# A change to a kernel

A Trainium2 kernel in Tile. Each change is traced through the code before it is run; then its result is given, and at the end why.

## The inputs

From the reference program:

~~~python
D_MODEL = 1024
BATCH = 1
SEQ = 1024
DEPTH = 1
CHUNK = 64
MIX_WIDTH = D_MODEL
CONV_CH = MIX_WIDTH // 2
CONV_WIDTH = 31
CONV_GROUPS = 8
HGRN_WIDTH = MIX_WIDTH - CONV_CH
HGRN_HEADS = 4
HGRN_DK = HGRN_WIDTH // HGRN_HEADS
HGRN_DV = HGRN_WIDTH // HGRN_HEADS
IN_COLS = 2 * CONV_CH + 4 * HGRN_WIDTH
D_FF = 4 * D_MODEL
RMS_EPS = 1e-6
GN_EPS = 1e-5
kernel_name = "hymba_conformer_hgrn2_adaln_block"
_first_inputs = setup_inputs
_narrow_inputs = setup_inputs
~~~

The reference program's inputs, by name, type and shape:

~~~text
x: float32 [1, 1024, 1024]
c: float32 [1, 1024]
w_ada: float32 [1, 1024, 6144]
b_ada: float32 [1, 6144]
lb_logits: float32 [2, 512]
g_pre_mix: float32 [1, 1024]
w_in: float32 [1, 1024, 3072]
b_in: float32 [1, 3072]
w_dw: float32 [1, 31, 512]
b_dw: float32 [1, 512]
gn_gain: float32 [1, 512]
gn_bias: float32 [1, 512]
g_hgrn_out: float32 [1, 512]
w_out: float32 [1, 1024, 1024]
g_post_mix: float32 [1, 1024]
g_pre_ffn: float32 [1, 1024]
w_up: float32 [1, 1024, 4096]
w_down: float32 [1, 4096, 1024]
g_post_ffn: float32 [1, 1024]
~~~

## The kernel

This version passes the check below. Parts that the changes do not touch are left out, as marked.

~~~python
from contextlib import ExitStack
import concourse.bass as bass
import concourse.tile as tile
from concourse import mybir
from concourse._compat import with_exitstack
F32 = mybir.dt.float32
F32R = mybir.dt.float32r
U32 = mybir.dt.uint32
BF16 = mybir.dt.bfloat16
AF = mybir.ActivationFunctionType
ALU = mybir.AluOpType
AX = mybir.AxisListType
P = 128
T = 1024
D = 1024
KT = D // P
NT = T // P
TAPS = 31
PADW = TAPS - 1
FF = 4096
NFF = FF // P
GRP = 2
POOL_TAPS = 8
NSLOT = 53
V_C, V_GPM, V_SHM, V_SCM, V_SHF, V_SCF = 0, 8, 16, 24, 32, 40
V_BIN, V_BDW, V_GNG, V_GNB, V_GHG, V_LB0, V_LB1, V_GPF, V_WDW = 48, 72, 76, 80, 84, 88, 92, 96, 104
V_N = V_WDW + 4 * TAPS
MASKED = (1, 2, 4, 8)
M_N = 128 + 64 * len(MASKED)
FIRST = (12, 8, 16)
NEAR = 1.0
MODS_AT = 4
EARLY, LATE = (0, 4, 1, 5, 2, 6), (3, 7)
ORDER = (4, 0, 13, 9, 17, 5, 1, 20, 14, 10, 18, 6, 2, 21, 15, 11, 19, 7, 3, 22, 23)
class Slots:
    def __init__(self, pool, n):
        self.pool, self.free = pool, list(range(n))
    def new(self, dtype=F32):
        return Slot(self, self.free.pop(0), dtype)
    def pair(self):
        return self.new(F32R), self.new(F32R)
class Slot:
    def __init__(self, owner, i, dtype):
        self.owner, self.i = owner, i
        t = owner.pool.tile([P, 1024], dtype, tag=f"s{i}", name=f"s{i}", bufs=1)
        if dtype == F32:
            self.f = t
        else:
            self.r = t
    def release(self):
        self.owner.free.append(self.i)
class Ring:
    def __init__(self, slots, n, dtype=F32):
        self.items = [slots.new(dtype) for _ in range(n)]
        self.k = self.back = 0
    def free(self):
        return self.k - self.back < len(self.items)
    def next(self):
        assert self.free()
        self.k += 1
        return self.items[(self.k - 1) % len(self.items)]
    def give(self, n=1):
        self.back += n
    def release(self):
        assert self.k == self.back
        for s in self.items:
            s.release()
def free_size(ap):
    n = 1
    for d in ap.shape[1:]:
        n *= d
    return n
class Banks:
    def __init__(self, weave, n):
        self.weave, self.n, self.used = weave, n, []
    def free(self):
        return len(self.used) < self.n or self.used[-self.n][1] <= self.weave.now + 0.2
    def take(self, t):
        self.used = self.used[1 - self.n:] + [[t, 1e9]]
        return t
    def done(self, t, key):
        for u in self.used:
            if u[0] is t:
                u[1] = self.weave.t[key]
class Marks:
    def __init__(self, weave):
        self.weave, self.t = weave, {}
    def put(self, name, key):
        self.t[name] = self.weave.t[key]
    def __call__(self, *names):
        return all(n in self.t and self.t[n] <= self.weave.now for n in names)
class Weave:
    def __init__(self):
        self.t = dict(PE=0.0, V=0.0, A=0.0, G=0.0, S=0.0)
        self.sides = []
    @property
    def now(self):
        return self.t["PE"]
    def spend(self, key, us):
        self.t[key] = max(self.t[key], self.now) + us
    def engine(self, eng, key, fixed, per):
        weave = self
        class Timed:
            def __getattr__(self, name):
                op = getattr(eng, name)
                def call(*a, **k):
                    o = a[0] if a else k["out"]
                    weave.spend(key, fixed + per(name) * free_size(o))
                    return op(*a, **k)
                return call
        return Timed()
    def after(self, key, extra=0.15):
        return max(self.t[key], self.now) + extra
    def idle(self, key, backlog):
        return lambda: self.t[key] - self.now < backlog
    def add(self, stream, rank=1):
        self.sides.append([0.0, rank, stream])
        self.sides.sort(key=lambda s: s[1])
        return stream
    def ready(self, due):
        return due() if callable(due) else due <= self.now
    def poll(self):
        progress = True
        while progress:
            progress = False
            for s in list(self.sides):
                if self.ready(s[0]):
                    progress = True
                    try:
                        s[0] = next(s[2])
                        if s[0] is None:
                            s[0] = self.now
                    except StopIteration:
                        self.sides.remove(s)
                    break
    def wait(self, due):
        self.poll()
        while not self.ready(due):
            times = [s[0] for s in self.sides if not callable(s[0])] + ([] if callable(due) else [due])
            times += [self.now + 0.1] * any(callable(d) for d in [due] + [s[0] for s in self.sides])
            times = [x for x in times if x > self.now]
            assert times and self.now < 1e5
            self.t["PE"] = min(times)
            self.poll()
    def run(self, main):
        for due in main:
            if due is None:
                self.poll()
            else:
                self.wait(due)
@with_exitstack
def block_kernel(ctx: ExitStack, tc: tile.TileContext, x, vecs, masks, rows, wada_t, wada_n,
                 win0, win, wout, wup, wdn, out):
    nc = tc.nc
    wv = Weave()
    V = wv.engine(nc.vector, "V", 0.065, lambda n: 1 / 960)
    A = wv.engine(nc.scalar, "A", 0.22, lambda n: 1 / 1400)
    G = wv.engine(nc.gpsimd, "G", 0.1, lambda n: 1 / 1000 if n == "tensor_scalar" else 1 / 460)
    S = wv.engine(nc.sync, "S", 0.0, lambda n: 1.46 / 1024)
    wv.t["S"] = 2.2
    TE = Tensor(nc.tensor, wv)
    after, idle = wv.after, wv.idle
    const = ctx.enter_context(tc.tile_pool(name="const", bufs=1))
    small = ctx.enter_context(tc.tile_pool(name="small", bufs=2))
    big = ctx.enter_context(tc.tile_pool(name="big", bufs=1))
    psum = ctx.enter_context(tc.tile_pool(name="psum", bufs=1, space=bass.MemoryType.PSUM))
    dram = ctx.enter_context(tc.tile_pool(name="dram", bufs=1, space=bass.MemoryType.DRAM))
    ctx.enter_context(tc.manual_schedule())
    slots = Slots(big, NSLOT)
    new, pair = slots.new, slots.pair
    def tiny(name, cols=1):
        return small.tile([P, 8], F32, tag="tiny", name=name, bufs=16)[:, 0:cols]
    def junkt():
        return small.tile([P, 1024], BF16, name="junk", bufs=1)
    def half512(name):
        return small.tile([P, 512], F32, tag="hf", name=name, bufs=2)
    marks = Marks(wv)
    mm = Banks(wv, 2)
    def ps2(name):
        return mm.take(psum.tile([P, 1024], F32, tag="mm", bufs=2, name=name))
    def ps_acc(name):
        return psum.tile([P, 1024], F32, tag="acc", bufs=1, name=name)
    aux = Banks(wv, 2)
    aux_free = aux.free
    def ps1(name):
        return aux.take(psum.tile([P, 512], F32, tag="aux", bufs=2, name=name))
    done1 = aux.done
    H0, H1 = slice(0, 512), slice(512, 1024)
    HALF = (H0, H1)
    def split(src, hi, lo, eng=V):
        A.activation(hi, src, AF.Copy)
        eng.tensor_tensor(lo, src, hi.bitcast(F32), ALU.subtract)
    vec = const.tile([P, V_N], F32, name="vec")
    S.dma_start(vec, vecs)
    msk = const.tile([P, M_N], F32, name="msk")
    ident = msk[:, 0:P]
    eye_u = ident.bitcast(U32)
    lev_u = {h: msk[:, P + 64 * i:P + 64 * (i + 1)].bitcast(U32) for i, h in enumerate(MASKED)}
    ones = const.tile([P, P], F32, name="ones")
    V.memset(ones, 1.0)
    mhalf = const.tile([P, 8], F32, name="mhalf")
    V.memset(mhalf, -0.5)
    c_act = const.tile([P, 8], F32, name="c_act")
    bsc = const.tile([P, 16], F32, name="bsc")
    lbm = const.tile([P, 4], F32, name="lbm")
    le = const.tile([P, 8], F32, name="le")
    lb = const.tile([P, 4], F32, name="lb")
    omlb = const.tile([P, 4], F32, name="omlb")
    gsm = const.tile([P, 8], F32, name="gsm")
    shm = const.tile([P, 8], F32, name="shm")
    gsf = const.tile([P, 8], F32, name="gsf")
    shf = const.tile([P, 8], F32, name="shf")
    def col(i, n=1):
        return vec[:, i:i + n]
    def bcol(j):
        return col(V_BIN + j)
    def consts_a():
        V.tensor_tensor(lbm, col(V_LB0, 4), col(V_LB1, 4), ALU.max)
        V.tensor_tensor(le[:, 0:4], col(V_LB0, 4), lbm, ALU.subtract)
        V.tensor_tensor(le[:, 4:8], col(V_LB1, 4), lbm, ALU.subtract)
        A.activation(le, le, AF.Exp)
        A.activation(c_act, col(V_C, 8), AF.Sigmoid)
        V.tensor_scalar(bsc[:, 0:8], col(V_SCM, 8), 1.0, None, ALU.add)
        V.tensor_scalar(bsc[:, 8:16], col(V_SCF, 8), 1.0, None, ALU.add)
# ... lines 225 to 228 left out
        V.tensor_scalar(omlb, lb, -1.0, 1.0, ALU.mult, ALU.add)
    def rstd_of(ss, n, scale, eps, name, eng=None):
        r = tiny(name, n)
        (eng or V).tensor_scalar(r, ss, scale, eps, ALU.mult, ALU.add)
        nc.gpsimd.tensor_tensor(r, r, mhalf[:, 0:n], ALU.pow)
        wv.spend("G", 0.3 + 0.17 * n)
        return r
    def sumsq(y, name):
        ss = tiny(name + "ss")
        A.activation(junkt(), y, AF.Square, accum_out=ss)
        return ss
    xn = [None] * NT
    def x_load(n):
        xn[n] = new()
        S.dma_start(xn[n].f, x[n * P:(n + 1) * P, :])
        return wv.t["S"]
    def x_norm(n, t):
        yield t + 2.0
        xt = xn[n].f
        ss = sumsq(xt, "ssx")
        yield after("A")
        r = rstd_of(ss, 1, 1.0 / D, 1e-6, "rx", G)
        if n % 2:
            yield after("G")
            V.tensor_scalar(xt, xt, r, None, ALU.mult)
            yield after("V")
        else:
            G.tensor_scalar(xt, xt, r, 0.0, ALU.mult, ALU.add)
            yield after("G")
        x_ready[0] += 1
# ... lines 259 to 263 left out
    def scratch():
        scratches.append(scratches.pop(0))
        return scratches[-1]
    def mod_put(chunk, jj, pm):
        sl = slice(jj * 4, jj * 4 + 4)
        if chunk:
            V.tensor_tensor(gsm[:, sl], pm[:, 0:4], bsc[:, sl], ALU.add)
            V.tensor_tensor(gsm[:, sl], gsm[:, sl], col(V_GPM + jj * 4, 4), ALU.mult)
        else:
            V.tensor_tensor(shm[:, sl], pm[:, 0:4], col(V_SHM + jj * 4, 4), ALU.add)
        mods[chunk, jj] = True
    def mod_block_v(chunk, jj, ring):
        acc = new()
        a = acc.f[:, H0]
# ... lines 278 to 301 left out
        acc.release()
    def mod_block(chunk, jj, ring):
        loads = []
        for kq in range(4):
# ... lines 306 to 330 left out
    def h_halves(k):
        return [tuple(t.r[:, h] for t in hT[k]) for h in HALF]
    def h_evac(ps, hi, lo, sc, bi):
        full = half512("hfull")
        A.activation(full, ps, AF.Identity, bias=bi, scale=sc)
        A.activation(hi, ps, AF.Identity, bias=bi, scale=sc)
        done1(ps, "A")
        V.tensor_tensor(lo, full, hi.bitcast(F32), ALU.subtract)
# ... lines 339 to 343 left out
    def w0_load(k2):
        w0 = w0ring.next().f[:, 0:6 * P]
        S.dma_start(w0, win0[k2])
        return w0, wv.t["S"]
    def first_w(k2, w0, t):
        yield t + 2.0
        for q in range(2):
            k = 2 * k2 + q
            yield idle("G" if k else "V", 0.8)
            ksl = slice(k * P, (k + 1) * P)
            for i in range(3):
                hi, lo = wfirst[i]
                split(w0[:, (q * 3 + i) * P:(q * 3 + i + 1) * P], hi.r[:, ksl], lo.r[:, ksl], G if k else V)
            marks.put(("w0", k), "G" if k else "V")
        w0ring.give()
    start_order = [(k, half) for half in range(2) for k in range(KT)]
    def first_h():
        for k, half in start_order:
            yield lambda: (1, k // 4) in mods and (0, k // 4) in mods and x_ready[0] >= 4 * half + 4
            yield aux_free
            pt = ps1("pt")
            for q in range(4):
                TE.transpose(pt[:, q * P:(q + 1) * P], xn[half * 4 + q].f[:, k * P:(k + 1) * P], ident)
            yield after("PE", 0.1)
            yield idle("A", 0.3)
            h_evac(pt, *h_halves(k)[half], gsm[:, k:k + 1], shm[:, k:k + 1])
            marks.put(("h", k, half), "V")
    def first_mm():
        for k, half in start_order:
            yield lambda: marks(("h", k, half), ("w0", k))
            for i in range(3):
                mm_k(TE, pfirst[i], [w.r for w in wfirst[i]], h_halves(k), k, KT, halves=(half,))
                yield
    def rest():
        yield lambda: mod_loads[0] == 4
        for k in range(2, 4):
            wv.add(first_w(k, *w0_load(k)), 3)
        for n in range(4, 8):
            wv.add(x_norm(n, x_load(n)), 0)
# ... lines 383 to 401 left out
    wv.run(start())
    wv.wait(lambda: not wv.sides)
    wextra.give(2)
    for r in (ring0, w0ring, wextra):
        r.release()
    for xt in xn:
# ... lines 408 to 410 left out
    class Loads:
        def __init__(self, srcs, ring):
            self.srcs, self.ring = srcs, ring
            self.staged, self.ready, self.k = [], [], 0
        def load(self):
            if self.k < len(self.srcs):
                st = stage.next()
                S.dma_start(st.f, self.srcs[self.k])
                self.staged.append(st)
                self.k += 1
        def split(self):
            if self.staged:
                st = self.staged.pop(0)
                hi, lo = self.ring.next(), self.ring.next()
                split(st.f, hi.r, lo.r)
                stage.give()
                self.ready.append((hi.r, lo.r, wv.t["V"]))
        def has(self, n=1):
            return lambda: len(self.ready) >= n and self.ready[n - 1][2] <= wv.now
        def get(self):
            return self.ready.pop(0)[:2]
        def used(self, n=1):
            self.ring.give(2 * n)
    mix = {}
    def put_mix(kt, half, fn):
        if (kt // 2, half) not in mix:
            mix[kt // 2, half] = pair()
        hi, lo = mix[kt // 2, half]
        sl = HALF[kt % 2]
        full = half512("mfull")
        fn(full)
        split(full, hi.r[:, sl], lo.r[:, sl])
        marks.put(("mix", kt, half), "V")
    def tap(j, s):
        return col(V_WDW + j * TAPS + PADW - s)
    convs = [dict() for _ in range(4)]
    heads = [dict() for _ in range(4)]
    def conv_gate(j, ps):
        u = convs[j]["u"] = new()
        A.activation(u.f, ps, AF.Sigmoid, bias=bcol(4 + j))
        mm.done(ps, "A")
        yield
    def conv_val(j, ps):
        u = convs[j]["u"]
        yield after("A")
        V.scalar_tensor_tensor(u.f, ps, bcol(j), u.f, ALU.add, ALU.mult)
        mm.done(ps, "V")
        yield after("V")
        wv.add(conv_far(j), 8)
        wv.add(conv_near(j), 9)
    def conv_far(j):
        c = convs[j]
        nd = TAPS - POOL_TAPS
        c["pacc"] = new()
        pa, uf = c["pacc"].f, c["u"].f
        prod = new()
        yield idle("G", 0.3)
        G.memset(pa[:, 0:nd], 0.0)
        G.tensor_scalar(pa[:, nd:], uf[:, 0:T - nd], tap(j, nd), 0.0, ALU.mult, ALU.add)
        for s in range(nd + 1, TAPS):
            yield idle("G", 0.3)
            G.tensor_scalar(prod.f[:, 0:T - s], uf[:, 0:T - s], tap(j, s), 0.0, ALU.mult, ALU.add)
            yield idle("G", 0.3)
            G.tensor_tensor(pa[:, s:], pa[:, s:], prod.f[:, 0:T - s], ALU.add)
        prod.release()
        c["far"] = True
    near_turn = [0]
    def conv_near(j):
        c = convs[j]
        uf = c["u"].f
        yield lambda: near_turn[0] == j
        acc = ps_acc("cacc")
        for s in range(0, TAPS - POOL_TAPS):
            yield idle("V", NEAR)
            if s == 0:
                V.tensor_scalar(acc, uf, tap(j, 0), col(V_BDW + j), ALU.mult, ALU.add)
            else:
                V.scalar_tensor_tensor(acc[:, s:], uf[:, 0:T - s], tap(j, s), acc[:, s:], ALU.mult, ALU.add)
        yield lambda: "far" in c
        V.tensor_tensor(c["pacc"].f, acc, c["pacc"].f, ALU.add)
        c["u"].release()
        near_turn[0] += 1
        for half in range(2):
            wv.add(conv_norm(j, half), 3)
    def conv_norm(j, half):
        y = convs[j]["pacc"]
        yield after("V")
        yield aux_free
        pt = ps1("cpt")
        for q in range(4):
            n = half * 4 + q
            TE.transpose(pt[:, q * P:(q + 1) * P], y.f[:, n * P:(n + 1) * P], ident)
        yield after("PE", 0.2)
        pv = pt.rearrange("p (a c) -> p a c", c=64)
        mu = tiny("gmu", 8)
        V.reduce_sum(mu, pv, axis=AX.X)
        V.tensor_scalar(mu, mu, 1.0 / 64, None, ALU.mult)
        scr = new()
        yc, sq = scr.f[:, H0], scr.f[:, H1]
        ycv = yc.rearrange("p (a c) -> p a c", c=64)
        V.tensor_tensor(ycv, pv, mu[:, :, None].broadcast_to([P, 8, 64]), ALU.subtract)
        done1(pt, "V")
        yield after("V")
        A.activation(sq, yc, AF.Square)
        yield after("A")
        var = tiny("gvar", 8)
        V.reduce_sum(var, sq.rearrange("p (a c) -> p a c", c=64), axis=AX.X)
        r = rstd_of(var, 8, 1.0 / 64, 1e-5, "gr")
        yield after("G")
        V.tensor_tensor(ycv, ycv, r[:, :, None].broadcast_to([P, 8, 64]), ALU.mult)
        yield after("V")
        yield aux_free
        pb = ps1("cpb")
        for q in range(4):
            TE.transpose(pb[:, q * P:(q + 1) * P], yc[:, q * P:(q + 1) * P], ident)
        yield after("PE", 0.2)
        z, sz = yc, sq
        A.activation(z, pb, AF.Identity, bias=col(V_GNB + j), scale=col(V_GNG + j))
# ... lines 529 to 539 left out
    def head_f(j, ps):
        hd = heads[j]
        f, K = hd["f"], hd["K"] = new(), new()
        A.activation(f.f, ps, AF.Sigmoid, bias=bcol(12 + j))
        mm.done(ps, "A")
        yield after("A")
        G.tensor_scalar(f.f, f.f, omlb[:, j:j + 1], lb[:, j:j + 1], ALU.mult, ALU.add)
        G.tensor_scalar(K.f, f.f, -1.0, 1.0, ALU.mult, ALU.add)
        hd["fk"] = after("G")
    def head_q(j, ps):
        hd = heads[j]
        q, Q = hd["q"], hd["Q"] = new(), new()
        A.activation(q.f, ps, AF.Sigmoid, bias=bcol(8 + j))
        yield after("A")
        V.scalar_tensor_tensor(q.f, ps, bcol(8 + j), q.f, ALU.add, ALU.mult)
        mm.done(ps, "V")
        yield hd["fk"]
        V.tensor_tensor(Q.f, q.f, hd["f"].f, ALU.mult)
        yield after("V")
        wv.add(head_att(j), 1)
# ... lines 560 to 616 left out
    def to_nat(src, dst):
        for half in range(2):
            yield aux_free
            pt = ps1("tn")
            for i in range(4):
                n = half * 4 + i
                TE.transpose(pt[:, i * P:(i + 1) * P], src[:, n * P:(n + 1) * P], ident)
            yield after("PE", 0.1)
            A.activation(dst[:, HALF[half]], pt, AF.Copy)
            done1(pt, "A")
    def head_v(j, ps):
        vT = new()
        A.activation(vT.f, ps, AF.Identity, bias=bcol(16 + j))
        mm.done(ps, "A")
        yield after("A")
        v = new()
        yield from to_nat(vT.f, v.f)
        vT.release()
        heads[j]["v"] = v
# ... lines 636 to 671 left out
    def head_gate(j, ps):
        sg = new()
        A.activation(sg.f, ps, AF.Sigmoid, bias=bcol(20 + j))
        yield after("A")
        V.scalar_tensor_tensor(sg.f, ps, bcol(20 + j), sg.f, ALU.add, ALU.mult)
        mm.done(ps, "V")
        heads[j]["g"] = sg
    def head_out(j, half):
# ... lines 680 to 682 left out
        po = ps1("po")
        for i in range(4):
            n = half * 4 + i
            sl = slice(n * P, (n + 1) * P)
            osl = po[:, i * P:(i + 1) * P]
            TE.matmul(osl, lhsT=att[:, n, :], rhs=v[:, sl], start=True, stop=(n == 0))
            if n:
                TE.matmul(osl, lhsT=Q[:, sl], rhs=St[:, sl], start=False, stop=True)
        if half:
            att_turn[0] += 1
        yield after("PE", 0.1)
        ov = po.rearrange("p (n c) -> p n c", c=P)
        scr = new()
        sq, on = scr.f[:, H0], scr.f[:, H1]
        A.activation(sq, po, AF.Square)
        yield after("A")
        ss = tiny("oss", 4)
        V.reduce_sum(ss, sq.rearrange("p (n c) -> p n c", c=P), axis=AX.X)
        r = rstd_of(ss, 4, 1.0 / P, 1e-6, "ors")
        yield after("G")
        V.tensor_tensor(on.rearrange("p (n c) -> p n c", c=P), ov,
                        r[:, :, None].broadcast_to([P, 4, P]), ALU.mult)
        done1(po, "V")
        yield after("V")
        yield aux_free
        pt = ps1("pot")
        for i in range(4):
            TE.transpose(pt[:, i * P:(i + 1) * P], on[:, i * P:(i + 1) * P], ident)
        yield after("PE", 0.1)
        put_mix(4 + j, half, lambda o: V.scalar_tensor_tensor(
            o, pt, col(V_GHG + j), sg.f[:, HALF[half]], ALU.mult, ALU.mult))
        done1(pt, "V")
        scr.release()
        if half:
            for s in (hd["v"], hd["Q"], hd["S"], sg):
                s.release()
    AFTER = (conv_val, conv_gate, head_q, head_f, head_v, head_gate)
    def mod_nat(chunk, ring, acc, backlog=1.0):
        for k in range(KT):
            yield ring.free
            wt = ring.next().f
            S.dma_start(wt, wada_n[chunk, k])
            yield wv.t["S"] + 2.0
            yield idle("V", backlog)
            if k == 0:
                V.tensor_scalar(acc.f, wt, c_act[:, 0:1], None, ALU.mult)
            else:
                V.scalar_tensor_tensor(acc.f, wt, c_act[:, k:k + 1], acc.f, ALU.mult, ALU.add)
            ring.give()
        yield after("V")
    grow = [None, None]
    def gate_rows(i, ring):
        acc = new()
        yield from mod_nat((0, 3)[i], ring, acc)
        grow[i] = new()
        g = grow[i].f
        br = ring.next().f
        S.dma_start(br, rows[2 * i:2 * i + 1, :].broadcast_to([P, D]))
        yield wv.t["S"] + 2.0
        for h in HALF:
            yield aux_free
            pg = ps1("pg")
            TE.matmul(pg, lhsT=ones, rhs=acc.f[:, h], start=True, stop=True)
            yield after("PE", 0.1)
            V.tensor_tensor(g[:, h], pg, br[:, h], ALU.add)
            done1(pg, "V")
        ring.give()
        gr = ring.next().f
        S.dma_start(gr, rows[2 * i + 1:2 * i + 2, :].broadcast_to([P, D]))
        yield wv.t["S"] + 2.0
        V.tensor_tensor(g, g, gr, ALU.mult)
        ring.give()
        acc.release()
    fcols = [False, False]
    def ffn_cols(which, ring):
        acc = new()
        yield from mod_nat(2 - which, ring, acc)
        yield aux_free
        pm = ps1("pm")
        for k in range(KT):
            TE.matmul(pm[:, k:k + 1], lhsT=acc.f[:, k * P:(k + 1) * P], rhs=ones[:, 0:1],
                      start=True, stop=True)
        acc.release()
        yield after("PE", 0.1)
        if which == 0:
            V.tensor_tensor(gsf, pm[:, 0:8], bsc[:, 8:16], ALU.add)
            V.tensor_tensor(gsf, gsf, col(V_GPF, 8), ALU.mult)
        else:
            V.tensor_tensor(shf, pm[:, 0:8], col(V_SHF, 8), ALU.add)
        done1(pm, "V")
        fcols[which] = True
    def mods_mid():
        yield from gate_rows(0, sring)
        yield from ffn_cols(0, sring)
        yield from ffn_cols(1, sring)
    wring.give(4)
    for j, ps in zip(FIRST, pfirst):
        wv.add(AFTER[j // 4](j % 4, ps), 0)
    def mixer():
        loads = Loads([win[j] for j in ORDER], wring)
        loads.load()
        loads.load()
        loads.split()
        for i, j in enumerate(ORDER):
            yield loads.has()
            yield mm.free
            w = loads.get()
            ps = ps2(f"pj{j}")
            for k in range(KT):
                if k == 1:
# ... lines 793 to 795 left out
                yield
            loads.used()
            wv.add(AFTER[j // 4](j % 4, ps), 0)
            if i == MODS_AT:
# ... lines 800 to 802 left out
    for hl in hT:
        for t in hl:
            t.release()
    wo = {}
    def load_wo():
        for k in EARLY + LATE:
            yield lambda: len(slots.free) > 6 and stage.free()
            st = stage.next()
            S.dma_start(st.f, wout[k * P:(k + 1) * P, :])
            yield wv.t["S"] + 2.0
            yield idle("V", 1.0)
            hi, lo = pair()
            split(st.f, hi.r, lo.r)
            stage.give()
            wo[k] = (hi, lo)
            marks.put(("wo", k), "V")
    wring.release()
    wv.add(load_wo(), 4)
    x2d = dram.tile([T, D], F32, name="x2d")
    h2 = {}
    def post(y, xt, gate, name):
        ss = sumsq(y, name)
        yield after("A")
        r = rstd_of(ss, 1, 1.0 / D, 1e-6, name + "r", G)
        yield after("G")
        for h in HALF:
            tmp = half512("ptmp")
            V.scalar_tensor_tensor(tmp, y[:, h], r, gate[:, h], ALU.mult, ALU.mult)
            V.tensor_tensor(xt[:, h], xt[:, h], tmp, ALU.add)
        mm.done(y, "V")
    xs = [None] * NT
    part = {}
    def part_evac(n, po):
        part[n] = new()
        A.activation(part[n].f, po, AF.Copy)
        mm.done(po, "A")
        yield
    def out_tile(n, po):
        tsl = slice(n * P, (n + 1) * P)
        xt = new()
        S.dma_start(xt.f, x[tsl, :])
        yield after("PE", 0.1)
        if n in part:
            V.tensor_tensor(part[n].f, po, part[n].f, ALU.add)
            mm.done(po, "V")
            po = part[n].f
            yield after("V")
        yield lambda: grow[0] is not None
        yield from post(po, xt.f, grow[0].f, "p")
        if n in part:
            part[n].release()
        S.dma_start(x2d[tsl, :], xt.f)
        yield after("V")
        ss = sumsq(xt.f, "ssx2")
        yield after("A")
        r = rstd_of(ss, 1, 1.0 / D, 1e-6, "rx2", G)
        G.tensor_scalar(xt.f, xt.f, r, 0.0, ALU.mult, ALU.add)
        yield after("G")
        xs[n] = xt
    def h2_half(half):
        yield lambda: all(xs[half * 4 + q] for q in range(4)) and all(fcols)
        for k in range(KT):
            yield aux_free
            pt = ps1("pt2")
            for q in range(4):
                TE.transpose(pt[:, q * P:(q + 1) * P], xs[half * 4 + q].f[:, k * P:(k + 1) * P], ident)
            if k % 2 == 0:
                h2[k // 2, half] = pair()
            hi, lo = (t.r[:, HALF[k % 2]] for t in h2[k // 2, half])
            yield after("PE", 0.1)
            h_evac(pt, hi, lo, gsf[:, k:k + 1], shf[:, k:k + 1])
            marks.put(("h2", half, k), "V")
        for q in range(4):
            xs[half * 4 + q].release()
    def out_mm(ns, ks, evac):
        pos = {}
        for k in ks:
            for n in ns:
                half, q = n // 4, n % 4
                yield lambda: marks(("mix", k, half), ("wo", k)) and (n in pos or mm.free())
                if n not in pos:
                    pos[n] = ps2("pout")
                po = pos[n]
                sl = slice((k % 2) * 512 + q * P, (k % 2) * 512 + (q + 1) * P)
                mm_step(TE, [po[:, H0], po[:, H1]], [m.r[:, sl] for m in mix[k // 2, half]],
                        [w.r for w in wo[k]], k == ks[0], k == ks[-1])
                if k == ks[-1]:
                    wv.add(evac(n, po), 0)
                yield
    def out_proj():
        for ns in (0, 1), (2,), (3,), (4,), (5,):
            yield from out_mm(ns, EARLY, part_evac)
        for n in range(4):
            yield from out_mm((n,), LATE, out_tile)
        wv.add(h2_half(0), 1)
        for n in (6, 7):
            yield from out_mm((n,), EARLY + LATE, out_tile)
        for k in EARLY:
            for t in wo[k]:
                t.release()
        for key in list(mix):
            if key[0] in (0, 2):
                for t in mix.pop(key):
                    t.release()
        wv.add(ffn_loads(), 5)
        for n in (4, 5):
            yield from out_mm((n,), LATE, out_tile)
        for m in mix.values():
            for t in m:
                t.release()
        wv.add(h2_half(1), 1)
        for k in LATE:
            for t in wo[k]:
                t.release()
    def h2_halves(k):
        return [tuple(t.r[:, HALF[k % 2]] for t in h2[k // 2, half]) if (k // 2, half) in h2 else None
                for half in range(2)]
    NS = 4
    groups = [(j, j + 1) for j in range(0, NFF - 4, 2)] + [tuple(range(NFF - 4, NFF))]
    yacc = [None] * NT
    us = {}
    wfirst2 = []
    def room(n):
        return lambda: len(slots.free) >= n
    def ffn_loads():
        for j in range(NS):
            yield lambda: stage.free() and len(slots.free) >= 6
            st = stage.next()
            S.dma_start(st.f, wup[j])
            yield wv.t["S"] + 2.0
            yield idle("V", 2.0)
            w = pair()
            split(st.f, w[0].r, w[1].r)
            stage.give()
            wfirst2.append(w)
            marks.put(("wup", j), "V")
    def up_evac(j, ps):
        r = rring.next().f
        us[j] = pair()
        hi, lo = (t.r for t in us[j])
        A.activation(r, ps, AF.Relu)
        mm.done(ps, "A")
        A.activation(hi, r, AF.Square)
        yield after("A")
        V.tensor_tensor(r, r, r, ALU.mult)
        V.tensor_tensor(lo, r, hi.bitcast(F32), ALU.subtract)
        rring.give()
        marks.put(("u", j), "V")
    def down_tile(g, n, halves):
        yield after("PE", 0.1)
        first = yacc[n] is None
        if first:
            yacc[n] = new()
        ys = [yacc[n].f[:, h] for h in HALF]
        for y, p in zip(ys, halves):
            if first:
                A.activation(y, p, AF.Copy)
            else:
                V.tensor_tensor(y, p, y, ALU.add)
        if n % 2 == 0:
            for p in halves:
                done1(p, "A" if first else "V")
        if g == len(groups) - 1:
            tsl = slice(n * P, (n + 1) * P)
            xt = new()
            S.dma_start(xt.f, x2d[tsl, :])
            yield after("V")
            yield from post(yacc[n].f, xt.f, grow[1].f, "f")
            S.dma_start(out[tsl, :], xt.f)
            xt.release()
    def evac_half(jj, half, ps):
        yield after("PE", 0.1)
        r = new()
        A.activation(r.f, ps, AF.Relu)
        mm.done(ps, "A")
        for i, j in enumerate(jj):
            if half == 0:
                us[j] = pair()
            A.activation(us[j][0].r[:, HALF[half]], r.f[:, HALF[i]], AF.Square)
        V.tensor_tensor(r.f, r.f, r.f, ALU.mult)
        yield after("A")
        for i, j in enumerate(jj):
            hi, lo = (t.r[:, HALF[half]] for t in us[j])
            V.tensor_tensor(lo, r.f[:, HALF[i]], hi.bitcast(F32), ALU.subtract)
            marks.put(("u", j), "V")
        r.release()
    def ffn_start():
        for half in range(2):
            for j0 in range(0, NS, 2):
                yield mm.free
                ps = ps2("pup")
                for i in range(2):
                    yield lambda: marks(("wup", j0 + i))
                    w = [t.r for t in wfirst2[j0 + i]]
                    for k in range(KT):
                        yield lambda: marks(("h2", half, k))
                        mm_one(TE, ps[:, HALF[i]], w, h2_halves(k)[half], k, KT)
                        yield
                wv.add(evac_half((j0, j0 + 1), half, ps), 0)
    def proj_and_start():
        yield from out_proj()
        yield from ffn_start()
    wv.run(proj_and_start())
    att_s.release()
    grow[0].release()
    sring.release()
    for w in wfirst2:
        for t in w:
            t.release()
    wring = Ring(slots, 4, F32R)
    dring = Ring(slots, 8, F32R)
    rring = Ring(slots, 1)
    ups = Loads([wup[j] for j in range(NS, NFF)], wring)
    downs = Loads([wdn[j * P:(j + 1) * P, :] for j in range(NFF)], dring)
    def up(j):
        yield ups.has()
        yield mm.free
        w = ups.get()
        ps = ps2("pup")
        for k in range(KT):
            mm_k(TE, ps, w, h2_halves(k), k, KT)
            yield
        ups.used()
        wv.add(up_evac(j, ps), 0)
    def down(g):
        js = groups[g]
        yield downs.has(len(js))
        ws = [downs.get() for _ in js]
        for n in range(NT):
            tsl = slice(n * P, (n + 1) * P)
            if n % 2:
                pd = ps_acc("pdn")
                halves = [pd[:, H0], pd[:, H1]]
            else:
                yield lambda: aux.free() and aux.used[-1][1] < wv.now + 0.2
                halves = [ps1("pdn0"), ps1("pdn1")]
            for i, j in enumerate(js):
                yield lambda: marks(("u", j))
                mm_step(TE, halves, [t.r[:, tsl] for t in us[j]], ws[i], i == 0, j == js[-1])
            wv.add(down_tile(g, n, halves), 0)
            yield
            if n in (0, 4):
                ups.load()
            if n in (2, 6):
                ups.split()
        downs.used(len(js))
        for j in js:
            for t in us[j]:
                t.release()
    def ffn():
        for _ in range(2):
            downs.load()
            downs.load()
            downs.split()
            downs.split()
        j = NS
        for g in range(len(groups)):
            if g == 8:
                wv.add(gate_rows(1, Ring(slots, 1)), 10)
            yield from down(g)
            for _ in range(2):
                if j < NFF:
                    downs.load()
                    yield from up(j)
                    downs.split()
                    j += 1
            if j == NFF:
                j += 1
                for hl in h2.values():
                    for t in hl:
                        t.release()
    wv.run(ffn())
    wv.wait(lambda: not wv.sides)
class Tensor:
    def __init__(self, te, weave):
        self.te, self.weave = te, weave
    def matmul(self, out, lhsT, rhs, **k):
        n, m = free_size(rhs), free_size(lhsT)
        if rhs.dtype == F32R:
            self.weave.t["PE"] += max(n, 2 * m) / 2400
        else:
            self.weave.t["PE"] += 4 * max(n, m) / 2400
        return self.te.matmul(out, lhsT=lhsT, rhs=rhs, **k)
    def transpose(self, out, in_, identity):
        self.weave.t["PE"] += 0.107
        return self.te.transpose(out, in_, identity)
def mm_k(TE, ps, w, h, k, nk, halves=(0, 1)):
    wh, wl = w
    ksl = slice(k * P, (k + 1) * P)
    for i in halves:
        TE.matmul(ps[:, i * 512:(i + 1) * 512], lhsT=wh[:, ksl], rhs=h[i][0], start=(k == 0), stop=False)
    for i in halves:
        TE.matmul(ps[:, i * 512:(i + 1) * 512], lhsT=wh[:, ksl], rhs=h[i][1], start=False, stop=False)
    for i in halves:
        TE.matmul(ps[:, i * 512:(i + 1) * 512], lhsT=wl[:, ksl], rhs=h[i][0], start=False,
                  stop=(k == nk - 1))
def mm_one(TE, ps, w, h, k, nk):
    ksl = slice(k * P, (k + 1) * P)
    for i, (a, b) in enumerate(((w[0], h[0]), (w[0], h[1]), (w[1], h[0]))):
        TE.matmul(ps, lhsT=a[:, ksl], rhs=b, start=(k == 0 and i == 0), stop=(k == nk - 1 and i == 2))
def mm_step(TE, halves, stat, mov, first, last):
    (sh, sl), (mh, ml) = stat, mov
    hs = [slice(0, 512), slice(512, 1024)]
    for i in range(2):
        TE.matmul(halves[i], lhsT=sh, rhs=mh[:, hs[i]], start=first, stop=False)
    for i in range(2):
        TE.matmul(halves[i], lhsT=sh, rhs=ml[:, hs[i]], start=False, stop=False)
    for i in range(2):
        TE.matmul(halves[i], lhsT=sl, rhs=mh[:, hs[i]], start=False, stop=last)
def pack_cols(np, a):
    return a.reshape(-1, P).T
def host_arrays(np, i):
    f = lambda n: np.asarray(i[n])
    b_ada, b_in = f("b_ada")[0], f("b_in")[0]
    wd = f("w_dw")[0].T.reshape(4, P, TAPS).transpose(1, 0, 2).reshape(P, 4 * TAPS)
# ... lines 1118 to 1133 left out
    win = wi.transpose(2, 1, 0, 3).reshape(24, P, D)
    win0 = wi[:, :, list(FIRST)].reshape(KT // 2, 2, P, 3 * P).transpose(0, 2, 1, 3).reshape(KT // 2, P, 6 * P)
    wup = f("w_up")[0].reshape(KT, P, NFF, P).transpose(2, 1, 0, 3).reshape(NFF, P, D)
    arrs = dict(x=f("x")[0], vecs=vecs, masks=masks, rows=rows, wada_t=wada_t, wada_n=wada_n,
                win0=win0, win=win, wout=f("w_out")[0], wup=wup, wdn=f("w_down")[0])
    return {k: np.ascontiguousarray(v) for k, v in arrs.items()}
def kernel(**inputs):
    import numpy as np
    import concourse.bacc as bacc
    from concourse.bass_utils import run_bass_kernel_spmd
    arrays = host_arrays(np, inputs)
    nc = bacc.Bacc("TRN2", target_bir_lowering=False, num_devices=1, dynamic_dma_scratch_size=1024)
    args = [nc.dram_tensor("in_" + n, a.shape, mybir.dt.from_np(a.dtype), kind="ExternalInput").ap()
            for n, a in arrays.items()]
    o = nc.dram_tensor("out_y", (T, D), F32, kind="ExternalOutput").ap()
    with tile.TileContext(nc) as tc:
        block_kernel(tc, *args, o)
    r = run_bass_kernel_spmd(nc, [{"in_" + n: a for n, a in arrays.items()}], core_ids=[0])
    return r.results[0]["out_y"].reshape(1, T, D)
~~~

## The check

Each version is built for the chip and then run in the instruction-level simulator with its race detector on. The run must end, and the outputs must be finite and agree with the reference within bounds. A version can fail by a data race, a semaphore race, a deadlock, NaN or inf, wrong values, a read of memory that it has not written, or a refusal by the build. The simulator fills memory that was never written with NaN and refuses most reads of bytes that still belong to an earlier tile. Tile gives a tile its slot at its first write; tiles of one tag take their slots in the order in which the code first writes them, while other ready work may be reordered; a deadlock over slots is found when the kernel is built.

## Change 1, to the kernel above

~~~diff
--- before.py
+++ after.py
@@ -20,18 +20,20 @@
 FF = 4096
 NFF = FF // P
 GRP = 2
-POOL_TAPS = 8
+FINAL = (0, 1, 2, 3, 4, 5, 6, 7)
+ACT_OF, ACT_TAPS = 2, 1
+POOL_TAPS = 11
 NSLOT = 53
 V_C, V_GPM, V_SHM, V_SCM, V_SHF, V_SCF = 0, 8, 16, 24, 32, 40
 V_BIN, V_BDW, V_GNG, V_GNB, V_GHG, V_LB0, V_LB1, V_GPF, V_WDW = 48, 72, 76, 80, 84, 88, 92, 96, 104
 V_N = V_WDW + 4 * TAPS
 MASKED = (1, 2, 4, 8)
 M_N = 128 + 64 * len(MASKED)
-FIRST = (12, 8, 16)
+FIRST = (4, 0, 12)
 NEAR = 1.0
 MODS_AT = 4
 EARLY, LATE = (0, 4, 1, 5, 2, 6), (3, 7)
-ORDER = (4, 0, 13, 9, 17, 5, 1, 20, 14, 10, 18, 6, 2, 21, 15, 11, 19, 7, 3, 22, 23)
+ORDER = (8, 5, 16, 1, 13, 9, 17, 20, 14, 10, 18, 6, 2, 21, 15, 11, 19, 7, 3, 22, 23)
 class Slots:
     def __init__(self, pool, n):
         self.pool, self.free = pool, list(range(n))
@@ -168,6 +170,9 @@
     ctx.enter_context(tc.manual_schedule())
     slots = Slots(big, NSLOT)
     new, pair = slots.new, slots.pair
+    def free(tiles):
+        for t in tiles:
+            t.release()
     def tiny(name, cols=1):
         return small.tile([P, 8], F32, tag="tiny", name=name, bufs=16)[:, 0:cols]
     def junkt():
@@ -206,6 +211,7 @@
     le = const.tile([P, 8], F32, name="le")
     lb = const.tile([P, 4], F32, name="lb")
     omlb = const.tile([P, 4], F32, name="omlb")
+    last_ss = const.tile([P, 2], F32, name="last_ss")
     gsm = const.tile([P, 8], F32, name="gsm")
     shm = const.tile([P, 8], F32, name="shm")
     gsf = const.tile([P, 8], F32, name="gsf")
@@ -468,10 +474,16 @@
         G.memset(pa[:, 0:nd], 0.0)
         G.tensor_scalar(pa[:, nd:], uf[:, 0:T - nd], tap(j, nd), 0.0, ALU.mult, ALU.add)
         for s in range(nd + 1, TAPS):
-            yield idle("G", 0.3)
-            G.tensor_scalar(prod.f[:, 0:T - s], uf[:, 0:T - s], tap(j, s), 0.0, ALU.mult, ALU.add)
-            yield idle("G", 0.3)
-            G.tensor_tensor(pa[:, s:], pa[:, s:], prod.f[:, 0:T - s], ALU.add)
+            for a, b in ((s, 512), (512, T)):
+                p = prod.f[:, a:b]
+                if s % ACT_OF < ACT_TAPS:
+                    yield idle("A", 0.8)
+                    A.activation(p, uf[:, a - s:b - s], AF.Copy, scale=tap(j, s))
+                else:
+                    yield idle("G", 0.3)
+                    G.tensor_scalar(p, uf[:, a - s:b - s], tap(j, s), 0.0, ALU.mult, ALU.add)
+                yield idle("G", 0.3)
+                G.tensor_tensor(pa[:, a:b], pa[:, a:b], p, ALU.add)
         prod.release()
         c["far"] = True
     near_turn = [0]
@@ -731,9 +743,9 @@
             ring.give()
         yield after("V")
     grow = [None, None]
-    def gate_rows(i, ring):
+    def gate_rows(i, ring, backlog=1.0):
         acc = new()
-        yield from mod_nat((0, 3)[i], ring, acc)
+        yield from mod_nat((0, 3)[i], ring, acc, backlog)
         grow[i] = new()
         g = grow[i].f
         br = ring.next().f
@@ -820,16 +832,14 @@
     wv.add(load_wo(), 4)
     x2d = dram.tile([T, D], F32, name="x2d")
     h2 = {}
-    def post(y, xt, gate, name):
+    def post(y, tmp, xt, gate, name):
         ss = sumsq(y, name)
         yield after("A")
+        V.tensor_tensor(tmp, y, gate, ALU.mult)
+        mm.done(y, "V")
         r = rstd_of(ss, 1, 1.0 / D, 1e-6, name + "r", G)
         yield after("G")
-        for h in HALF:
-            tmp = half512("ptmp")
-            V.scalar_tensor_tensor(tmp, y[:, h], r, gate[:, h], ALU.mult, ALU.mult)
-            V.tensor_tensor(xt[:, h], xt[:, h], tmp, ALU.add)
-        mm.done(y, "V")
+        V.scalar_tensor_tensor(xt, tmp, r, xt, ALU.mult, ALU.add)
     xs = [None] * NT
     part = {}
     def part_evac(n, po):
@@ -839,6 +849,7 @@
         yield
     def out_tile(n, po):
         tsl = slice(n * P, (n + 1) * P)
+        yield lambda: len(slots.free) > 0
         xt = new()
         S.dma_start(xt.f, x[tsl, :])
         yield after("PE", 0.1)
@@ -847,10 +858,12 @@
             mm.done(po, "V")
             po = part[n].f
             yield after("V")
+        else:
+            yield lambda: len(slots.free) > 0
+            part[n] = new()
         yield lambda: grow[0] is not None
-        yield from post(po, xt.f, grow[0].f, "p")
-        if n in part:
-            part[n].release()
+        yield from post(po, part[n].f, xt.f, grow[0].f, "p")
+        part[n].release()
         S.dma_start(x2d[tsl, :], xt.f)
         yield after("V")
         ss = sumsq(xt.f, "ssx2")
@@ -892,28 +905,22 @@
     def out_proj():
         for ns in (0, 1), (2,), (3,), (4,), (5,):
             yield from out_mm(ns, EARLY, part_evac)
-        for n in range(4):
-            yield from out_mm((n,), LATE, out_tile)
-        wv.add(h2_half(0), 1)
-        for n in (6, 7):
-            yield from out_mm((n,), EARLY + LATE, out_tile)
-        for k in EARLY:
-            for t in wo[k]:
-                t.release()
-        for key in list(mix):
-            if key[0] in (0, 2):
-                for t in mix.pop(key):
-                    t.release()
-        wv.add(ffn_loads(), 5)
-        for n in (4, 5):
-            yield from out_mm((n,), LATE, out_tile)
-        for m in mix.values():
-            for t in m:
-                t.release()
+        last_full = max(FINAL.index(n) for n in (6, 7))
+        for i, n in enumerate(FINAL):
+            yield from out_mm((n,), LATE if n < 6 else EARLY + LATE, out_tile)
+            if n == 3:
+                for kk in range(4):
+                    free(mix[kk, 0])
+                wv.add(h2_half(0), 1)
+                wv.add(ffn_loads(), 5)
+            if i == last_full:
+                for k in EARLY:
+                    free(wo[k])
+                free(mix[0, 1] + mix[2, 1])
+        for k in LATE:
+            free(wo[k])
+        free(mix[1, 1] + mix[3, 1])
         wv.add(h2_half(1), 1)
-        for k in LATE:
-            for t in wo[k]:
-                t.release()
     def h2_halves(k):
         return [tuple(t.r[:, HALF[k % 2]] for t in h2[k // 2, half]) if (k // 2, half) in h2 else None
                 for half in range(2)]
@@ -943,33 +950,46 @@
         A.activation(r, ps, AF.Relu)
         mm.done(ps, "A")
         A.activation(hi, r, AF.Square)
-        yield after("A")
-        V.tensor_tensor(r, r, r, ALU.mult)
+        A.activation(r, r, AF.Square)
+        yield after("A")
         V.tensor_tensor(lo, r, hi.bitcast(F32), ALU.subtract)
         rring.give()
         marks.put(("u", j), "V")
-    def down_tile(g, n, halves):
+    def down_tile(g, n, pd):
         yield after("PE", 0.1)
         first = yacc[n] is None
         if first:
             yacc[n] = new()
-        ys = [yacc[n].f[:, h] for h in HALF]
-        for y, p in zip(ys, halves):
-            if first:
-                A.activation(y, p, AF.Copy)
-            else:
-                V.tensor_tensor(y, p, y, ALU.add)
-        if n % 2 == 0:
-            for p in halves:
-                done1(p, "A" if first else "V")
+            A.activation(yacc[n].f, pd, AF.Copy)
+        else:
+            V.tensor_tensor(yacc[n].f, pd, yacc[n].f, ALU.add)
+        mm.done(pd, "A" if first else "V")
         if g == len(groups) - 1:
             tsl = slice(n * P, (n + 1) * P)
             xt = new()
             S.dma_start(xt.f, x2d[tsl, :])
             yield after("V")
-            yield from post(yacc[n].f, xt.f, grow[1].f, "f")
+            yield from post(yacc[n].f, yacc[n].f, xt.f, grow[1].f, "f")
             S.dma_start(out[tsl, :], xt.f)
             xt.release()
+    def down_last(n, pd):
+        tsl = slice(n * P, (n + 1) * P)
+        xt = new()
+        S.dma_start(xt.f, x2d[tsl, :])
+        y, gate = yacc[n].f, grow[1].f
+        tmps = [half512("ptmp") for _ in HALF]
+        for i, h in enumerate(HALF):
+            yield lambda: marks(("last", i))
+            V.tensor_tensor(y[:, h], pd[:, h], y[:, h], ALU.add)
+            A.activation(junkt()[:, h], y[:, h], AF.Square, accum_out=last_ss[:, i:i + 1])
+            V.tensor_tensor(tmps[i], y[:, h], gate[:, h], ALU.mult)
+        yield after("A")
+        G.tensor_tensor(last_ss[:, 0:1], last_ss[:, 0:1], last_ss[:, 1:2], ALU.add)
+        r = rstd_of(last_ss[:, 0:1], 1, 1.0 / D, 1e-6, "fr", G)
+        yield after("G")
+        for tmp, h in zip(tmps, HALF):
+            V.scalar_tensor_tensor(xt.f[:, h], tmp, r, xt.f[:, h], ALU.mult, ALU.add)
+            S.dma_start(out[tsl, h], xt.f[:, h])
     def evac_half(jj, half, ps):
         yield after("PE", 0.1)
         r = new()
@@ -1030,16 +1050,22 @@
         ws = [downs.get() for _ in js]
         for n in range(NT):
             tsl = slice(n * P, (n + 1) * P)
-            if n % 2:
-                pd = ps_acc("pdn")
-                halves = [pd[:, H0], pd[:, H1]]
-            else:
-                yield lambda: aux.free() and aux.used[-1][1] < wv.now + 0.2
-                halves = [ps1("pdn0"), ps1("pdn1")]
+            if n % 2 == 0:
+                yield mm.free
+            pd = ps_acc("pdn") if n % 2 else ps2("pdn")
+            if g == len(groups) - 1 and n == NT - 1:
+                wv.add(down_last(n, pd), 0)
+                for h in range(2):
+                    for i, j in enumerate(js):
+                        mm_half(TE, pd[:, HALF[h]], [t.r[:, tsl] for t in us[j]],
+                                [w[:, HALF[h]] for w in ws[i]], i == 0, j == js[-1])
+                        yield
+                    marks.put(("last", h), "PE")
+                break
             for i, j in enumerate(js):
                 yield lambda: marks(("u", j))
-                mm_step(TE, halves, [t.r[:, tsl] for t in us[j]], ws[i], i == 0, j == js[-1])
-            wv.add(down_tile(g, n, halves), 0)
+                mm_step(TE, [pd[:, H0], pd[:, H1]], [t.r[:, tsl] for t in us[j]], ws[i], i == 0, j == js[-1])
+            wv.add(down_tile(g, n, pd), 0)
             yield
             if n in (0, 4):
                 ups.load()
@@ -1058,7 +1084,7 @@
         j = NS
         for g in range(len(groups)):
             if g == 8:
-                wv.add(gate_rows(1, Ring(slots, 1)), 10)
+                wv.add(gate_rows(1, Ring(slots, 1), 0.1), 10)
             yield from down(g)
             for _ in range(2):
                 if j < NFF:
@@ -1096,6 +1122,11 @@
     for i in halves:
         TE.matmul(ps[:, i * 512:(i + 1) * 512], lhsT=wl[:, ksl], rhs=h[i][0], start=False,
                   stop=(k == nk - 1))
+def mm_half(TE, ps, stat, mov, first, last):
+    (sh, sl), (mh, ml) = stat, mov
+    TE.matmul(ps, lhsT=sh, rhs=mh, start=first, stop=False)
+    TE.matmul(ps, lhsT=sh, rhs=ml, start=False, stop=False)
+    TE.matmul(ps, lhsT=sl, rhs=mh, start=False, stop=last)
 def mm_one(TE, ps, w, h, k, nk):
     ksl = slice(k * P, (k + 1) * P)
     for i, (a, b) in enumerate(((w[0], h[0]), (w[0], h[1]), (w[1], h[0]))):
~~~

### Trace

1. The hunks, in order.
- Constants: `POOL_TAPS` 8 to 11, `ACT_OF, ACT_TAPS = 2, 1`, `FIRST = (4, 0, 12)`, new `ORDER`, `FINAL`.
- `free` helper; const tile `last_ss` [P, 2].
- `conv_far`: each tap is split at column 512; the product runs on ScalarE or GpSimd into `prod`.
- `gate_rows`: `backlog` argument, trace timing only.
- `post`: takes `tmp`; gate multiply comes before `rstd_of`; tag "hf" unused there.
- `out_tile`: room waits; `part[n] = new()` as scratch for n = 6, 7.
- `out_proj`: order 0..7; releases of `mix` and `wo` moved; `ffn_loads` starts after n = 3.
- `up_evac`: in-place Square moves to ScalarE.
- `down_tile`, `down_last`, `down`: even n uses tag "mm" instead of two "aux" banks; last tile goes by halves.
- `ffn`: backlog 0.1; `mm_half` added.

2. Are all 24 projection blocks covered once? `FIRST` has 4, 0, 12. `ORDER` has 8, 5, 16, 1, 13, 9, 17, 20, 14, 10, 18, 6, 2, 21, 15, 11, 19, 7, 3, 22, 23, which is 21 entries; with `FIRST`, 0..23 each once. `win0` is built from `list(FIRST)`, so the weights follow. Prerequisites: `conv_val(j)` reads `convs[j]["u"]` at once, and 4+j precedes j everywhere (4,0; 5,1; 6,2; 7,3). `head_q(j)` reads `hd["fk"]`; 12 precedes 8, 13 precedes 9, 14 precedes 10, 15 precedes 11. `wv.add` only appends and sorts stably, so `conv_gate(0)` is polled before `conv_val(0)`. The allocation of `pfirst` lies in the omitted lines. If one of the three uses tag "acc", `conv_near(0)` now allocates "cacc" early, and its first write waits for a ScalarE or VectorE reader that was traced earlier, with no cycle.

3. `conv_far` indices: nd = 31 − 11 = 20. `conv_near` covers s = 0..19; the memset covers `pa[:, 0:20]`, and s = 20 writes `pa[:, 20:]`. For s = 21 (21 % 2 = 1, GpSimd): (21, 512) reads `uf[:, 0:491]` into 491 columns; (512, 1024) reads `uf[:, 491:1003]`, 512 columns. For s = 22 (ScalarE): `uf[:, 0:490]`, then `uf[:, 490:1002]`. For s = 30: `uf[:, 0:482]` and `uf[:, 482:994]`. Output column t gets `uf[t − s]`, as before. Each add reads only the `p` just written. `tap(j, 30)` is column `V_WDW + 31j`, in range.

4. Is `AF.Copy` with `scale=tap(j, s)` legal? The scale is an fp32 [P, 1] SBUF pointer and no bias is given. The Trainium skill, "ScalarE activation tables", states that scale may be a per-partition pointer for any table, and that Copy gets its own operand handling in the back end; it does not say what that handling is. Elsewhere the kernel pairs pointer scales with `AF.Identity`. A small chance of refusal stays open. The ScalarE write and GpSimd read of `prod` are plain accesses to one tile, which Tile orders.

5. `post` with `tmp` equal to `y`: for n < 6, `po = part[n].f` and `tmp = part[n].f`. `sumsq(y, name)` is traced first and reads `y`; `V.tensor_tensor(tmp, y, gate, ALU.mult)` overwrites it afterwards, a tracked write-after-read on identical ranges. The result xt + (y·gate)·r equals the old formula up to rounding. For n = 6, 7, `y` is PSUM with one PSUM input per instruction, and `part[n]` is first written by that multiply. Membership `n in part` is tested before the assignment, so the branch is right. `grow[0]` becomes non-None before `g` is filled; the read now comes one yield earlier, but `mods_mid` starts at i = 4 of a 21-step mixer, long before `out_proj`, and `grow[1]` starts at g = 8 of 15 groups with a lower backlog.

6. Does the lower backlog delay `gate_rows(1)` past its use? `idle("V", 0.1)` holds when the VectorE clock is less than 0.1 ahead. Each `up` spends 8 × 6 × 0.213 ≈ 10 µs of PE time, while `up_evac` now puts one op of 1.1 µs on VectorE. Eight loads of about 3.5 µs each fit in groups 8..13, each about 40 µs. The rows are done before group 14.

7. Releases in `out_proj`. `mix` keys are (kt // 2, half). After n = 3, `mix[0..3, 0]` are freed; n ≥ 4 has half = 1 and never reads them. `last_full` = 7, so `wo[EARLY]` lives through n = 7. Half-1 pairs are freed after n = 7. Each `mix` pair is freed exactly once. EARLY holds k = 2, 6 and LATE k = 3, 7, all read before these releases. A released slot makes a new tile of the same tag whose first write waits on the old readers.

8. Slot count. During n = 4..7, live: `wo` 16, `mix` half 1 8, `h2` half 0 up to 8, `wfirst2` at most 8, `part`, `xs`, plus `grow[0]`, `att_s`, `sring`, `stage`. `ffn_loads` takes a pair only after `len(slots.free) >= 6`, and `out_tile` waits for room, but `h2_half(0)` calls `pair()` unguarded. After n = 3, eight slots return, matching the eight `h2` needs; parts 0..3 also return. Roughly 16 + 8 + 8 + 4 (`xs` 0..3) + 2 parts + 2 new `xt` + rings about 6 = 46 of 53 before `wfirst2`, which the guard limits. The ring sizes are omitted, so the total cannot be closed exactly; an empty `pop(0)` would be a build error.

9. `up_evac`: `hi` = Square(r) reads `r`, then `r` = Square(r) in place, both on ScalarE with tracked dependencies. `lo` = r² − hi with the same Square, so hi + lo is consistent. Is `rring` (one item) free at the next `next()`? The next `up` takes 10 µs, far longer than three activations.

10. PSUM in `down`. Tag "mm" has 2 slots of 2 banks, shared with "pup". Even n waits `mm.free`, and `mm.done(pd, ...)` closes it; for "acc" tiles it matches nothing, harmlessly. Odd n: "acc" for n + 2 is first written after tile n + 1's matmuls (≥ 2.5 µs), and `down_tile(n)` reads 0.1 µs after its matmuls, so the read is traced earlier. Across groups likewise. With `first`, one ScalarE Copy spans two banks, as `part_evac` does over `po`; the read is 1024 fp32.

11. `down_last`, n = 7, `pd` in "acc". `mm_half` writes bank 0 for h = 0 with start at i = 0, stop at j = 31; bank 1 separately. `marks.put(("last", 0), "PE")` precedes the read of `pd[:, H0]`, while PE writes the other bank. The missing `marks(("u", j))` wait is covered by n = 0..6, which waited on the same marks. `last_ss[:, 0]` and `[:, 1]` are written by `accum_out` before the GpSimd add. `tmps` takes both "hf" slots, first written in order, and no other "hf" user remains in this phase. `junkt()` makes a fresh tile per call, only written. The two `out` stores cover disjoint halves. `break` skips loads at n = 7, where none exist, and `downs.used` still runs.

12. Weighing: no fault follows from the printed lines. The riskiest access is the in-place `V.tensor_tensor(tmp, y, gate, ALU.mult)`, closed by `ss = sumsq(y, name)` being traced before it. Open risks are build-time ones: slot exhaustion around n = 4..7 and the Copy with a pointer scale. The forecast is a pass.

Verdict before the run: it passes the check (chance of passing: 66 in 100).

### Result

The version passed the check.

## Why change 1 passed

A near version deadlocked:

~~~text
DeadlockException: Deadlock detected!
Tile ptmp_3677 (needed by I-3679, InstTensorTensor from kernel.py::111) is waiting for a slot of tag 'hf' of pool 'small' (bufs=2); all of that tag's slots are held by ptmp_3661, ptmp_3662.
Tile pout_3720 (needed by I-3721, InstMatmult from kernel.py::1112) is waiting for a slot of tag 'mm' of pool 'psum' (bufs=2); all of that tag's slots are held by pout_3651, pout_3684.
If the tiles on a line above must be live at the same time, raise bufs= for their tag or give some of them another tag.
  line 1181, in kernel: with tile.TileContext(nc) as tc:
~~~

From that version to this one:

~~~diff
--- before.py
+++ after.py
@@ -212,4 +212,5 @@
     lb = const.tile([P, 4], F32, name="lb")
     omlb = const.tile([P, 4], F32, name="omlb")
+    last_ss = const.tile([P, 2], F32, name="last_ss")
     gsm = const.tile([P, 8], F32, name="gsm")
     shm = const.tile([P, 8], F32, name="shm")
@@ -832,15 +833,12 @@
     x2d = dram.tile([T, D], F32, name="x2d")
     h2 = {}
-    def post(y, xt, gate, name):
+    def post(y, tmp, xt, gate, name):
         ss = sumsq(y, name)
-        tmps = [half512("ptmp") for _ in HALF]
-        for tmp, h in zip(tmps, HALF):
-            V.tensor_tensor(tmp, y[:, h], gate[:, h], ALU.mult)
+        yield after("A")
+        V.tensor_tensor(tmp, y, gate, ALU.mult)
         mm.done(y, "V")
-        yield after("A")
         r = rstd_of(ss, 1, 1.0 / D, 1e-6, name + "r", G)
         yield after("G")
-        for tmp, h in zip(tmps, HALF):
-            V.scalar_tensor_tensor(xt[:, h], tmp, r, xt[:, h], ALU.mult, ALU.add)
+        V.scalar_tensor_tensor(xt, tmp, r, xt, ALU.mult, ALU.add)
     xs = [None] * NT
     part = {}
@@ -861,8 +859,10 @@
             po = part[n].f
             yield after("V")
+        else:
+            yield lambda: len(slots.free) > 0
+            part[n] = new()
         yield lambda: grow[0] is not None
-        yield from post(po, xt.f, grow[0].f, "p")
-        if n in part:
-            part[n].release()
+        yield from post(po, part[n].f, xt.f, grow[0].f, "p")
+        part[n].release()
         S.dma_start(x2d[tsl, :], xt.f)
         yield after("V")
@@ -970,8 +970,7 @@
             S.dma_start(xt.f, x2d[tsl, :])
             yield after("V")
-            yield from post(yacc[n].f, xt.f, grow[1].f, "f")
+            yield from post(yacc[n].f, yacc[n].f, xt.f, grow[1].f, "f")
             S.dma_start(out[tsl, :], xt.f)
             xt.release()
-    last_ss = tiny("fss", 2)
     def down_last(n, pd):
         tsl = slice(n * P, (n + 1) * P)
~~~

The weak place was the scratch in `post`. The change moves the gate multiply ahead of `rstd_of`, so the product stays live across `yield after("G")`. The near version kept it in `half512("ptmp")`, tag 'hf', `bufs=2`: one `post` held both slots (ptmp_3661, ptmp_3662) until its final `scalar_tensor_tensor`. A second `out_tile` stream, traced during those yields, asked for ptmp_3677. Its multiply I-3679 likely stood ahead of the releasing instructions in VectorE's order, hence the cycle; the wait of pout_3720 on tag 'mm' likely follows from it. The rule comes from the message: tiles of one tag that are live together may not exceed `bufs`.

The earlier kernel was safe because each `tmp` was written and read with no yield between. This version takes a per-tile scratch: `post(po, part[n].f, ...)`, `part[n] = new()` for n = 6, 7, and `yacc[n].f` in `down_tile`. The overwrite is safe because `sumsq(y, name)` is traced before `V.tensor_tensor(tmp, y, gate, ALU.mult)`, and Tile orders the pair.

`down_last` still holds both 'hf' slots across yields, but it runs once, and the concurrent `post` calls no longer use that tag. The near version's deadlock was found at build and gave no program. This version on a chip: not run.

The trace in hindsight. Steps 5 and 11 decided it: the `sumsq` ordering and "no other "hf" user remains". The trace never said why `post` had to leave 'hf'.

Step 8's sum "= 46 of 53" adds up: 16+8+8+4+2+2+6 = 46. It is a rough count, since it allows two new `xt` where `xs` 4..7 can reach four. Step 6: "each about 40 µs" is true; `down` costs 8×2×6×0.213 ≈ 20 µs plus two `up` at 10 µs, which gives 40, so it stands too. 

The pass settles the slot count (step 8) and the build's acceptance of Copy with a pointer scale (step 4). Steps 2 and 8 rested on left-out lines (`pfirst`, ring sizes).

To carry over. When a reordering makes a scratch tile live across a yield in a generator that several streams run at once, count the tiles of that tag held by all overlapping streams against `bufs`, or confirm that each stream has its own tile.
